# A change to a kernel

A Trainium2 kernel in Tile. Each change is traced through the code before it is run; then its result is given, and at the end why.

## The inputs

From the reference program:

~~~python
D_MODEL = 2048
BATCH = 1
SEQ = 256
DEPTH = 1
HEAD_DIM = 128
ATTN_HEADS = 8
ATTN_KV_HEADS = 2
ATTN_GROUP = ATTN_HEADS // ATTN_KV_HEADS
WINDOW = 128
ATTN_BLOCK = 128
N_BUCKETS = 32
MAX_DISTANCE = 128
DN_HEADS = 8
DN_KEY_DIM = 128
DN_VAL_DIM = 128
CONV_WIDTH = 5
DN_CHUNK = 64
MIX_WIDTH = ATTN_HEADS * HEAD_DIM + DN_HEADS * DN_VAL_DIM
PEER_HEADS = 8
PEER_NKEYS = 128
PEER_EXPERTS = PEER_NKEYS * PEER_NKEYS
PEER_QDIM = 256
PEER_HALF = PEER_QDIM // 2
PEER_TOPK = 16
PEER_BLOCK = 128
DEEPNORM_ALPHA = (2.0 * DEPTH) ** 0.25
DEEPNORM_BETA = (8.0 * DEPTH) ** -0.25
LN_EPS = 1e-5
RMS_EPS = 1e-6
SPLIT_SIZES = (ATTN_HEADS * HEAD_DIM, ATTN_KV_HEADS * HEAD_DIM, ATTN_KV_HEADS * HEAD_DIM,
               DN_HEADS * DN_KEY_DIM, DN_HEADS * DN_KEY_DIM, DN_HEADS * DN_VAL_DIM, DN_HEADS * DN_VAL_DIM,
               2 * DN_HEADS, 2 * DN_HEADS)
IN_WIDTH = int(sum(SPLIT_SIZES))
SPLIT_POINTS = tuple(int(c) for c in np.cumsum(SPLIT_SIZES)[:-1])
def setup_inputs(seed: int = 0) -> dict:
    key = jax.random.key(seed)
    ks = jax.random.split(key, 17)
    f32 = jnp.float32
    nrm = lambda k, shape, scale: jax.random.normal(k, shape, f32) * scale
    x = nrm(ks[0], (BATCH, SEQ, D_MODEL), 1.0)
    w_in = nrm(ks[1], (DEPTH, D_MODEL, IN_WIDTH), D_MODEL ** -0.5)
    conv_w = nrm(ks[2], (DEPTH, CONV_WIDTH, CONV_CH), CONV_WIDTH ** -0.5)
    a_log = jnp.log(jax.random.uniform(ks[3], (DEPTH, 2, DN_HEADS), f32, 1.0, 16.0))
    dt = jnp.exp(jax.random.uniform(ks[4], (DEPTH, 2, DN_HEADS), f32, math.log(1e-3), math.log(1e-1)))
    dt_bias = dt + jnp.log(-jnp.expm1(-dt))
    dn_norm_w = 1.0 + nrm(ks[5], (DEPTH, DN_VAL_DIM), 0.02)
    attn_sink = nrm(ks[6], (DEPTH, ATTN_HEADS), 0.5)
    rel_bias = nrm(ks[7], (N_BUCKETS, ATTN_HEADS), 0.5)
    w_out = nrm(ks[8], (DEPTH, MIX_WIDTH, D_MODEL), MIX_WIDTH ** -0.5 * DEEPNORM_BETA)
    ln1_g = 1.0 + nrm(ks[9], (DEPTH, D_MODEL), 0.02)
    ln1_b = nrm(ks[10], (DEPTH, D_MODEL), 0.02)
    peer_wq = nrm(ks[11], (DEPTH, D_MODEL, PEER_HEADS * PEER_QDIM), D_MODEL ** -0.5)
    peer_keys = nrm(ks[12], (DEPTH, 2, PEER_NKEYS, PEER_HALF), PEER_HALF ** -0.5)
    peer_u = nrm(ks[13], (DEPTH, PEER_EXPERTS, D_MODEL), D_MODEL ** -0.5)
    peer_v = nrm(ks[14], (DEPTH, PEER_EXPERTS, D_MODEL), DEEPNORM_BETA * PEER_HEADS ** -0.5)
    ln2_g = 1.0 + nrm(ks[15], (DEPTH, D_MODEL), 0.02)
    ln2_b = nrm(ks[16], (DEPTH, D_MODEL), 0.02)
    return {"x": x, "w_in": w_in, "conv_w": conv_w, "a_log": a_log, "dt_bias": dt_bias,
            "dn_norm_w": dn_norm_w, "attn_sink": attn_sink, "rel_bias": rel_bias, "w_out": w_out,
            "ln1_g": ln1_g, "ln1_b": ln1_b, "peer_wq": peer_wq, "peer_keys": peer_keys,
            "peer_u": peer_u, "peer_v": peer_v, "ln2_g": ln2_g, "ln2_b": ln2_b}
def setup_inputs(seed=0):
    import zlib
    import numpy as np
    out = dict(_drawn_inputs(seed))
    spreads = {}
    factors = {'dn_norm_w': 7.108, 'attn_sink': 41.436, 'ln2_g': 7.541, 'ln2_b': 7.966, 'rel_bias': 4.424}
    for name, (base, spread) in spreads.items():
        noise = np.random.default_rng([zlib.crc32(name.encode()), seed]).standard_normal(out[name].shape)
        drawn = base * np.exp(spread * noise) if base else spread * noise
        out[name] = __import__('jax').numpy.asarray(drawn.astype(out[name].dtype))
    for name, factor in factors.items():
        out[name] = (out[name] * factor).astype(out[name].dtype)
    return out
~~~

## The kernel

This version passes the check below. Parts that the changes do not touch are left out, as marked.

~~~python
from collections import deque
from contextlib import ExitStack
import numpy as np
import concourse.bass as bass
from concourse import mybir
F32 = mybir.dt.float32
F32R = mybir.dt.float32r
BF16 = mybir.dt.bfloat16
F16 = mybir.dt.float16
U32 = mybir.dt.uint32
I32 = mybir.dt.int32
AF = mybir.ActivationFunctionType
ALU = mybir.AluOpType
AX = mybir.AxisListType
PSUM = bass.MemoryType.PSUM
DRAM = bass.MemoryType.DRAM
P = 128
T = 256
TB = 2
D = 2048
# ... lines 21 to 24 left out
ALPHA = 2.0 ** 0.25
# ... lines 26 to 30 left out
NJ = 128
JH = 64
AHEAD = 200
# ... lines 34 to 38 left out
WARM = 12
WARM1 = 10
UP = 2
DECAYS = {(1, 1): (2, 3), (2, 1): (3, 4), (3, 1): (4, 5), (3, 4): (5, 6), (4, 1): (6, 8)}
EXPS = {(2, 4): (2, 4), (4, 4): (4, 8)}
DEEP = 8
LATE = 4
# ... lines 46 to 53 stand in the diff
    nc = tc.nc
    show = dbg or (lambda *_: None)
    ctx = ExitStack()
    with ctx:
        base = ctx.enter_context(tc.tile_pool(name="base", bufs=1))
        stm = ctx.enter_context(tc.tile_pool(name="stm", bufs=2))
        sml = ctx.enter_context(tc.tile_pool(name="sml", bufs=2))
        psum = ctx.enter_context(tc.tile_pool(name="psum", bufs=4, space=PSUM))
        dram = ctx.enter_context(tc.tile_pool(name="dram", bufs=1, space=DRAM))
# ... lines 63 to 66 left out
        def fps():
            turn[1] += turn[0]
            return (gps, sps)[turn[1] % 2]()
        def cps():
            t = psum.tile([P, 512], F32, tag="c", name="cps", bufs=4)
            return t
        def sps():
            t = psum.tile([P, 512], F32, tag="s", name="sps", bufs=2)
            return t
        def row(src):
            return bass.AP(tensor=src.tensor, offset=src.offset, ap=[[0, P], [1, D]])
        share = [128]
        depth = [stm, 4]
        def stream(src, w=512, into=None):
            n = src.shape[1]
            raw = stm.tile([P, 1024], F32, tag="raw", name="raw", bufs=3)
            nc.sync.dma_start(raw[:, :n], src)
            parts = []
            for c in range(0, n, w):
# ... lines 86 to 90 left out
                m = w - share[0]
                with tc.high_priority(offset=AHEAD):
                    nc.scalar.activation(hi[:, :w], raw[:, c:c + w], AF.Copy)
                    nc.vector.tensor_sub(lo[:, :m], raw[:, c:c + m], hi[:, :m].bitcast(F32))
                    if m < w:
                        nc.gpsimd.tensor_sub(lo[:, m:w], raw[:, c + m:c + w], hi[:, m:w].bitcast(F32))
                parts.append((hi, lo))
            return parts
        def stationary(src):
            for half in range(2):
                parts = stream(src[half])
                for k in range(8):
                    hi, lo = parts[k // 4]
                    c = slice(k % 4 * P, k % 4 * P + P)
                    yield half * 8 + k, hi[:, c], lo[:, c]
        def block(src, m2):
            ps = fps()
            for kt, hi, lo in stationary(src):
# ... lines 109 to 117 left out
        def pieces(src, m2):
            ps = fps()
            for kt, hi, lo in stationary(src):
                for i, (w, s) in enumerate(((hi, 0), (hi, 1), (lo, 0))):
# ... lines 122 to 126 left out
        def narrow(src, m2):
            gen = pieces(src, m2)
            while True:
                try:
                    next(gen)
                except StopIteration as e:
                    return e.value
        def w_out_mms(acc, parts, p, first, last, tbs=(0, 1)):
            for c, (hi, lo) in enumerate(parts):
                for tb in tbs:
                    r = slice(tb * P, tb * P + P)
                    for j, (n, w) in enumerate(((0, hi), (0, lo), (1, hi))):
                        nc.tensor.matmul(acc[tb], mix2[:, p * 2 + c, n, r], w, start=first and c + j == 0,
                                         stop=last and c == 1 and j == 2)
        def w_out_quarter(q, acc):
            for p in ORDER:
                w_out_mms(acc, stream(a["w_out"][q, p]), p, p == ORDER[0], p == ORDER[-1])
                yield
        def gather(ps, out):
            tmp = uw.tile([P, T], F32, tag="tmp", name="tmp")
            nc.scalar.activation(tmp, ps[:, T:], AF.Copy)
            nc.vector.tensor_add(out, ps[:, :T], tmp)
        ident = base.tile([P, P], F32)
        nc.gpsimd.dma_start(ident, a["c_ident"])
        mhalf = base.tile([P, 4], F32)
        nc.vector.memset(mhalf, -0.5)
        def scales(st):
# ... lines 154 to 160 left out
            nc.vector.scalar_tensor_tensor(nb, mv[:, 0:1], -1.0, rs, op0=ALU.mult, op1=ALU.mult)
            return rs, nb, mv[:, 0:1]
        mpool = ctx.enter_context(tc.tile_pool(name="mpool", bufs=1))
        x2 = mpool.tile([P, KT, 2, T], F32R, tag="m2", name="x2")
        hnat_d = dram.tile([T, D], F32)
        fd = dram.tile([AH, 511], F32)
        fw_d = dram.tile([AH, P, 512], F32)
        lsc = dram.tile([DH, 4, 4, 32, 32], F32)
        xsc = dram.tile([DH, 4, 4, 32, 32], F32)
        V = nc.vector
        G = nc.gpsimd
        with tc.tile_pool(name="mixp", bufs=1) as mixp:
            mix2 = mixp.tile([P, KT, 2, T], F32R)
            with tc.tile_pool(name="fc", bufs=1) as fc, tc.tile_pool(name="fw", bufs=2) as fw:
# ... lines 175 to 177 left out
                def load_x(k, n):
                    raw = big("xr").rearrange("p (k u) t -> p k (u t)", u=2)[:, :n]
                    nc.sync.dma_start(raw, a["xT"][:, k * T:(k + n) * T].rearrange("p (k t) -> p k t", t=T))
                    return k, n, raw
                def split_x(k, n, raw):
                    nc.scalar.activation(x2[:, k:k + n, 0], raw, AF.Copy)
                    nc.vector.tensor_sub(x2[:, k:k + n, 1], raw, x2[:, k:k + n, 0].bitcast(F32))
                rest = fw.tile([P, 512], BF16, tag="c2", name="rest", bufs=5)
                V.memset(rest, 0.0)
                pw = cps()
                for _ in range(WARM):
# ... lines 189 to 191 left out
                pav = [gps() for _ in range(TB)]
                share[0] = 0
                xs = [load_x(*XP[0])]
                for m, (k0, n) in enumerate(WAV):
# ... lines 196 to 198 left out
                    if m + 1 < len(XP):
                        xs.append(load_x(*XP[m + 1]))
                    for k, (hi, lo) in enumerate(parts):
                        kt = k0 + k
                        c = slice(0, 288)
                        for tb in range(TB):
                            r = slice(tb * P, tb * P + P)
# ... lines 206 to 209 left out
                for tb in range(TB):
                    V.tensor_copy(ba[:, tb], pav[tb][:, 256:288])
                    nc.scalar.activation(avs[:, tb].rearrange("p g d -> p (g d)"), pav[tb][:, :256], AF.Copy)
                share[0] = 128
# ... lines 214 to 217 left out
                cut = np.cumsum([0, 16, 16, 2 * P, 120, 3 * P, 1, AH])
                part = [cst[:, i:j] for i, j in zip(cut[:-1], cut[1:])]
                dtb, nea, nw, sink = part[0], part[1], part[5], part[6]
                negm, lvl = (part[i].rearrange("p (n i) -> p n i", i=P) for i in (2, 4))
                tri = fw.tile([P, 2, P], F32, tag="c2", name="tri", bufs=5)
                nc.gpsimd.dma_start(tri, a["c_tri"])
                cw = part[3].rearrange("p (n i) -> p n i", i=5)
# ... lines 225 to 235 left out
                b16 = lambda t: t[:, None, :].to_broadcast([P, TB, 16])
# ... lines 237 to 243 left out
                V.scalar_tensor_tensor(y, z, -1.0, z, op0=ALU.mult, op1=ALU.max)
# ... lines 245 to 274 left out
                def decay(h):
# ... lines 276 to 280 left out
                    for tb in range(TB):
                        for d in range(2):
                            m = tb * 2 + d
                            col = gc[:, tb, d * 8 + h:d * 8 + h + 1]
# ... lines 285 to 358 left out
                def substitute(h0):
                    hs = slice(h0, h0 + GROUP)
                    n = GROUP * 16
                    rows = lambda t: t[:n].rearrange("p m i -> p (m i)")
# ... lines 363 to 382 left out
                def chain(h):
                    kq, rv, brk = kqs[:, h], rvs[:, h], brks[:, h]
                    lt = lm[:, h]
                    flat = lambda t: t.rearrange("p m i -> p (m i)")
# ... lines 387 to 392 left out
                    def off(x, li):
                        pp = cps()
# ... lines 395 to 452 left out
                    ob = fw.tile([P, TB, P], F32, tag="t1", name="ob", bufs=8)
# ... lines 454 to 519 left out
                def attend(h, qa):
                    bias = fw.tile([P, 384], F32, tag="bias", name="bias")
                    nc.gpsimd.dma_start(bias, bass.AP(tensor=fw_d.tensor, offset=fw_d.offset + h * P * 512 + 127,
                                                      ap=[[511, P], [1, 384]]))
                    kv = h // 4
                    pss = sps()
# ... lines 526 to 529 left out
                    for qb in range(TB):
                        c0 = (1 - qb) * P
                        V.scalar_tensor_tensor(sc[:, qb], psv[:, qb], QK_SCALE, bias[:, c0:c0 + T],
                                               op0=ALU.mult, op1=ALU.add)
                    mx = fw.tile([P, TB], F32, tag="mx", name="mx")
                    V.reduce_max(mx, sc, axis=AX.X)
                    V.tensor_scalar(mx, mx, sink[:, h:h + 1], -1.0, op0=ALU.max, op1=ALU.mult)
# ... lines 537 to 544 left out
                    for qb in range(TB):
                        nc.scalar.activation(sc[:, qb], sc[:, qb], AF.Copy, scale=den[:, qb:qb + 1])
                    yield
                    ppt = sps()
# ... lines 549 to 553 left out
                    nc.scalar.activation(pt.rearrange("p k t -> p (k t)"), ppt, AF.Copy)
                    yield
                    po = sps()
                    for kb in range(2):
                        nc.tensor.matmul(po[:, :T], avs[:, kb, kv], pt[:, kb], start=kb == 0, stop=kb == 1)
                    nc.scalar.activation(mix2[:, h, 0], po[:, :T], AF.Copy)
                    V.tensor_sub(mix2[:, h, 1], po[:, :T], mix2[:, h, 0].bitcast(F32))
                    yield
                def pump(gen, n):
                    for _ in range(n):
                        next(gen, None)
                turn[0] = True
                preps = [prepare(h) for h in range(DH)]
                next(preps[0])
                pg = cps()
# ... lines 569 to 587 left out
                pgt = cps()
# ... lines 589 to 602 left out
                for h in range(DH + 1):
                    for n, i in enumerate((h, h, h - 1, h - 1, h)):
                        if 0 <= i < DH and (h or n):
                            next(preps[i], None)
# ... lines 607 to 612 left out
                share[0] = 256
                for h, n in enumerate((10, 6, 4, 3, 3, 2, 4)):
# ... lines 615 to 617 left out
                share[0] = 128
                def pairs():
                    for h in range(0, DH, 2):
                        for _ in zip(chain(h), chain(h + 1)):
# ... lines 622 to 627 left out
                def attention():
                    qa = yield from query_block(0)
                    for h in range(AH):
                        gen = attend(h, qa)
                        next(gen)
# ... lines 633 to 635 left out
                        for _ in gen:
                            yield
                for k, _ in enumerate(attention()):
# ... lines 639 to 646 left out
                for _ in chains:
                    pass
                pump(first, 8)
            show("mix2", mix2.bitcast(F32))
            with tc.tile_pool(name="lnp", bufs=1) as lnp:
                hx = lnp.tile([P, TB, D], F32)
# ... lines 653 to 656 left out
                accs += [[cps(), cps()], [cps(), cps()], [sps(), sps()]]
                st = [lnp.tile([P, 4, 6], F32, name=f"st{tb}") for tb in range(TB)]
                h2 = mpool.tile([P, KT, 2, T], F32R, tag="m2", name="h2")
                def drain(tb, q):
                    c = slice(q * 512, q * 512 + 512)
                    V.scalar_tensor_tensor(hx[:, tb, c], hx[:, tb, c], ALPHA, accs[q][tb], op0=ALU.mult, op1=ALU.add)
# ... lines 663 to 668 left out
                def norm1(tb):
                    if tb:
                        pw = sps()
# ... lines 672 to 674 left out
                    rs, nb, _ = scales(st[tb])
                    for q in range(4):
                        y = hx[:, tb, q * 512:q * 512 + 512]
                        nc.scalar.activation(y, y, AF.Identity, scale=rs, bias=nb)
                        pth = cps()
# ... lines 680 to 683 left out
                        for k in range(4):
                            kt = q * 4 + k
                            V.tensor_scalar(ht[:, k], pv4[:, k], gb1[:, 0, kt:kt + 1], gb1[:, 1, kt:kt + 1],
                                            op0=ALU.mult, op1=ALU.add)
                        o = lambda s: h2[:, q * 4:q * 4 + 4, s, tb * P:tb * P + P]
                        nc.scalar.activation(o(0), ht, AF.Copy)
                        V.tensor_sub(o(1), ht, o(0).bitcast(F32))
                    nc.gpsimd.dma_start(hnat_d[tb * P:tb * P + P], hx[:, tb])
                for _ in w_out_quarter(1, accs[1]):
                    pass
                drains(0)
                held = {}
                for n, _ in enumerate(w_out_quarter(2, accs[2])):
# ... lines 697 to 699 left out
                for tb in range(TB):
                    for n, p in enumerate(ORDER):
                        if p not in held:
                            held[p] = hold(p)
                        w_out_mms(accs[3], held[p], p, n == 0, n == 7, (tb,))
                    if tb == 0:
                        drains(2)
                    drain(tb, 3)
                    norm1(tb)
# ... lines 709 to 724 stand in the diff
        jt = up.tile([P, T], F16)
# ... lines 726 to 731 stand in the diff
        uw = rctx.enter_context(tc.tile_pool(name="uwr", bufs=2))
        rt = rctx.enter_context(tc.tile_pool(name="rt", bufs=2))
        keys = rt.tile([P, 2, P], F32, tag="keys", name="keys", bufs=1)
        nc.gpsimd.dma_start(keys, a["keysT"])
        rout = [[rt.tile([P, 8, 16], F32, tag=f"r{n}{tb}", name="rout", bufs=1) for n in "ijg"] for tb in range(TB)]
        scs = {}
        def q_block(h, part):
            qt = rt.tile([P, T], F32, tag="qt", name="qt", bufs=3)
            nc.scalar.activation(qt, narrow(a["wq"][h * 2 + part], h2), AF.Copy)
            return h, part, qt
        def score(h, part, qt):
            if part == 0:
                scs[h] = [cps(), None]
            pss = scs[h][0]
            for tb in range(TB):
                nc.tensor.matmul(pss[:, (tb * 2 + part) * P:(tb * 2 + part + 1) * P], qt[:, tb * P:tb * P + P],
                                 keys[:, part], start=True, stop=True)
            if part == 1:
                sc = rt.tile([P, TB, 2, P], F32, tag="sc", name="sc", bufs=8)
                nc.scalar.activation(sc.rearrange("p a b c -> p (a b c)"), pss, AF.Copy)
                scs[h][1] = sc
        def top16(src, val, idx, w):
            V.max(val[:, 0:8], src)
            V.max_index(idx[:, 0:8], val[:, 0:8], src)
            V.match_replace(w, val[:, 0:8], src, -3.0e38)
            V.max(val[:, 8:16], w)
            V.max_index(idx[:, 8:16], val[:, 8:16], w)
        def route(h):
            sc = scs[h][1]
            for tb in range(TB):
                sv = rt.tile([P, 2, 16], F32, tag="sv", name="sv")
                si = rt.tile([P, 2, 16], U32, tag="si", name="si")
                w = rt.tile([P, 256], F32, tag="w", name="w")
                for part in range(2):
                    top16(sc[:, tb, part], sv[:, part], si[:, part], w[:, :P])
                yield
                cd = rt.tile([P, 16, 16], F32, tag="cd", name="cd")
                V.tensor_add(cd, sv[:, 0, :, None].to_broadcast([P, 16, 16]),
                             sv[:, 1, None, :].to_broadcast([P, 16, 16]))
                ti = rt.tile([P, 3, 16], U32, tag="ti", name="ti")
                top16(cd.rearrange("p a b -> p (a b)"), rout[tb][2][:, h], ti[:, 0], w)
                V.tensor_single_scalar(ti[:, 1], ti[:, 0], 4, op=ALU.logical_shift_right)
                V.tensor_single_scalar(ti[:, 2], ti[:, 0], 15, op=ALU.bitwise_and)
                ab = rt.tile([P, 2, 16], F16, tag="ab", name="ab")
                V.tensor_copy(ab, ti[:, 1:3])
                sf = rt.tile([P, 2, 16], F16, tag="sf", name="sf")
                V.tensor_copy(sf, si)
                yield
                oh = rt.tile([P, 2, 16, 16], F16, tag="oh", name="oh")
                for part in range(2):
                    V.tensor_tensor(oh[:, part], ab[:, part, :, None].to_broadcast([P, 16, 16]), iota16,
                                    op=ALU.is_equal)
                    V.tensor_tensor(oh[:, part], oh[:, part], sf[:, part, None, :].to_broadcast([P, 16, 16]),
                                    op=ALU.mult)
                    V.tensor_reduce(rout[tb][part][:, h], oh[:, part], axis=AX.X, op=ALU.add)
                yield
        def gates(tb):
            gv = rout[tb][2]
            b8 = lambda x: x.to_broadcast([P, 8, 16])
            top = rt.tile([P, 8, 1], F32, tag="top", name="top")
            V.tensor_copy(top, gv[:, :, 0:1])
            V.tensor_tensor(gv, gv, b8(top), op=ALU.subtract)
            nc.scalar.activation(gv, gv, AF.Exp)
            sm = rt.tile([P, 8], F32, tag="sm", name="sm")
            V.tensor_reduce(sm, gv, axis=AX.X, op=ALU.add)
            V.reciprocal(sm, sm)
            V.tensor_tensor(gv, gv, b8(sm[:, :, None]), op=ALU.mult)
            show(f"ri{tb}", rout[tb][0])
            show(f"rj{tb}", rout[tb][1])
            show(f"rg{tb}", gv)
            pr = cps()
            for n in range(3):
                nc.tensor.transpose(pr[:, n * P:n * P + P], rout[tb][n].rearrange("p h s -> p (h s)"), ident)
            r = slice(tb * P, tb * P + P)
            V.tensor_copy(it[:, r], pr[:, 0:P])
            V.tensor_copy(jt[:, r], pr[:, P:2 * P])
# ... lines 808 to 821 stand in the diff
                gb = uw.tile([P, 2, 4, JH, 2], F16, tag="gb", name="gb")
                for n in range(2):
                    V.tensor_tensor(gb[:, n], ob, pair(gp[:, n, ts], JH), op=ALU.mult)
                for t in range(8):
                    for n in range(2):
# ... lines 827 to 833 stand in the diff
                else:
                    V.scalar_tensor_tensor(dst, pvw, 1 / GATE, dst, op0=ALU.mult, op1=ALU.mult)
                yield
        def u_block(j):
            if routing[0]:
                act = narrow(a["u"][j], h2)
            else:
                act = uw.tile([P, T], F32, tag="act", name="act")
# ... lines 842 to 877 stand in the diff
            pc = sps()
            nc.tensor.matmul(pc[:JH, 0:2], used, one, start=True, stop=True)
            cnt = up.tile([JH, 1], F32, tag="cnt", name="cnt")
            V.tensor_copy(cnt, pc[:JH, 0:1])
# ... lines 882 to 919 stand in the diff
            for c0 in range(0, D, m):
                if w["split"]:
                    hi = w["pool"].tile([P, m], F32R, tag="vhi", name="vhi", bufs=w["split"])
                    lo = w["pool"].tile([P, m], F32R, tag="vlo", name="vlo", bufs=w["split"])
                else:
                    hi = stm.tile([P, m], F32R, tag="hi", name="hi", bufs=4)
                    lo = stm.tile([P, m], F32R, tag="lo", name="lo", bufs=4)
                with tc.high_priority(offset=AHEAD):
                    nc.scalar.activation(hi, raw[:, c0:c0 + m], AF.Copy)
                    V.tensor_sub(lo, raw[:, c0:c0 + m], hi.bitcast(F32))
                for n in range(m // 512):
                    r = slice(n * 512, n * 512 + 512)
                    yield c0 // 512 + n, hi[:, r], lo[:, r]
        def add(out, wh, wl, parts, first, last):
            for n, hi, lo in parts:
                for i, (x, y) in enumerate(((wh, hi), (wh, lo), (wl, hi))):
                    nc.tensor.matmul(out[n], x, y, start=first and i == 0, stop=last and i == 2)
        kit = [None]
        def value_sum(h, tb, first, last):
            n = CAP // 2
            rows, parts, raws = {}, {}, {}
# ... lines 941 to 974 stand in the diff
        def blocks():
            last = None
            for h in range(8):
                for part in range(2):
                    q = q_block(h, part)
                    if last:
# ... lines 981 to 983 left out
            for j in range(NJ):
# ... lines 985 to 987 left out
                done[0] = j + 1
                yield
        done = [0]
        turn[:] = True, 0
        share[0] = 256
        work = blocks()
        next(work), next(work), next(work)
        depth[:] = deep, DEEP
        for h in range(8):
            for n, _ in enumerate(route(h)):
                if n != 3:
                    next(work)
        for tb in range(TB):
            gates(tb)
            next(work)
        rctx.close()
        routing[0] = False
        depth[:] = stm, 4
# ... lines 1006 to 1086 stand in the diff
        tail = mpool.tile([P, 4, D], F32, tag="m2", name="tail")
        st = [vw.tile([P, 4, 6], F32, name=f"st{tb}", bufs=1) for tb in range(TB)]
        def load_tail():
            for k in range(2):
                for n in range(2):
                    nc.sync.dma_start(tail[:, n], hnat_d[n * P:n * P + P]) if k == 0 else None
                    yield
                for n in range(2, 4):
                    nc.sync.dma_start(tail[:, n], row(a["ln2" if k else "ln1"][n - 2]))
                    yield
                if k == 0:
                    for n, op in ((2, ALU.mult), (3, ALU.add)):
                        for c in range(0, D, 1024):
                            nc.gpsimd.tensor_tensor(tail[:, 0:2, c:c + 1024], tail[:, 0:2, c:c + 1024],
                                                    tail[:, n:n + 1, c:c + 1024].to_broadcast([P, TB, 1024]), op=op)
                    for _ in range(16):
                        yield
        def finish_columns(tb, k, c0, c1, rs, nb, pool):
            y = tail[:, tb, c0:c1]
            g, b = tail[:, 2, c0:c1], tail[:, 3, c0:c1]
            if pool:
                nc.scalar.activation(y, y, AF.Identity, scale=rs, bias=nb[0])
                nc.gpsimd.tensor_tensor(y, y, g, op=ALU.mult)
                nc.gpsimd.tensor_tensor(y, y, b, op=ALU.add)
            else:
                V.scalar_tensor_tensor(y, y, nb[1], g, op0=ALU.subtract, op1=ALU.mult)
                V.scalar_tensor_tensor(y, y, rs, b, op0=ALU.mult, op1=ALU.add)
            (nc.scalar if k and pool else nc.sync).dma_start(a["out"][tb * P:tb * P + P, c0:c1], y)
        def combine(tb, scale):
            for n in range(4):
                y = tail[:, tb, n * 512:n * 512 + 512]
                if scale is not None:
                    V.scalar_tensor_tensor(y, y, scale, acc[tb][n], op0=ALU.mult, op1=ALU.add)
                yield V.bn_stats(st[tb][:, n], y)
        def finish_rows(tb, k, scale=ALPHA):
            for _ in combine(tb, scale):
                pass
# ... lines 1124 to 1126 left out
        over = up.tile([P, 1], I32, name="over")
        def any_over():
            most = up.tile([P, 1], F32, name="most")
            V.reduce_max(most, totals, axis=AX.X)
            V.tensor_single_scalar(over, most, CAP * P + 0.5, op=ALU.is_gt)
        def fallback():
            rv = nc.values_load(over[0:1, 0:1], min_val=0, max_val=1)
            with tc.If(rv > 0):
# ... lines 1135 to 1162 stand in the diff
        fallback()
def _masks():
    i = np.arange(P)
    r, c = i[:, None], i[None, :]
    f = np.float32
    tri = np.stack([r <= c, r >= c], 1).astype(f)
    neg = np.where(tri > 0, f(0), f(NEG)).astype(f)
    lvl = np.stack([((r // (2 * b) == c // (2 * b)) & (r // b > c // b)).astype(f) for b in (32, 64)]
                   + [(r // 32 == c // 32).astype(f)], 1)
    return tri, neg, lvl
def _bucket():
    oh = np.zeros((33, 511), np.float32)
    for n in range(511):
# ... lines 1176 to 1179 left out
        else:
            k = d if d < 8 else min(15, 8 + sum(d >= t for t in (12, 16, 23, 32, 46, 64, 91)))
# ... lines 1182 to 1186 left out
def layout(inputs):
    import ml_dtypes
    i = {k: np.asarray(v) for k, v in inputs.items()}
    x = i["x"].reshape(T, D)
    w = i["w_in"][0]
    tri, neg, lvl = _masks()
    row = lambda t: np.broadcast_to(t.reshape(1, -1), (P, t.size))
    consts = [row(i["dt_bias"]), row(i["a_log"]), neg,
              i["conv_w"][0].reshape(5, 24, P).transpose(2, 1, 0), lvl, i["dn_norm_w"], row(i["attn_sink"])]
    r = {
        "xT": x.reshape(T, KT, P).transpose(2, 1, 0).reshape(P, KT * T),
        "x": x,
        "wT": _blocks(np.concatenate([w[:, :1280], w[:, 1536:5632]], 1)),
        "w_av": np.concatenate([w[:, 1280:1536], w[:, 5632:]], 1).reshape(KT, P, 288).transpose(1, 0, 2)
                .reshape(P, KT * 288),
        "rel_bias": i["rel_bias"],
        "w_out": i["w_out"][0].reshape(KT // 2, 2, P, 4, 512).transpose(3, 0, 2, 1, 4).reshape(4, KT // 2, P, 1024),
        "ln1": np.stack([i["ln1_g"].reshape(D), i["ln1_b"].reshape(D)]),
        "ln1_gb": np.stack([i[n].reshape(KT, P).T for n in ("ln1_g", "ln1_b")], 1),
        "wq": _blocks(i["peer_wq"][0]),
        "keysT": i["peer_keys"][0].transpose(2, 0, 1),
# ... lines 1208 to 1214 stand in the diff
        "c_bucket": _bucket(),
        "c_tri": tri,
        "c_sel": np.tile(np.eye(32, dtype=np.float32), (3, 1)).astype(ml_dtypes.bfloat16),
        "c_iota": np.tile(np.arange(P, dtype=np.float32), (P, 1)).astype(np.float16),
    }
    return {k: np.ascontiguousarray(v) for k, v in r.items()}
def kernel(**inputs):
# ... lines 1222 to 1226 left out
    a = {k: nc.dram_tensor(k, v.shape, mybir.dt.from_np(v.dtype), kind="ExternalInput").ap()
         for k, v in arrays.items()}
    a["out"] = nc.dram_tensor("out", (T, D), F32, kind="ExternalOutput").ap()
# ... lines 1230 to 1232 left out
    return r.results[0]["out"].reshape(1, T, D)
~~~

## The check

Each version is built for the chip and then run in the instruction-level simulator with its race detector on. The run must end, and the outputs must be finite and agree with the reference within bounds. A version can fail by a data race, a semaphore race, a deadlock, NaN or inf, wrong values, a read of memory that it has not written, or a refusal by the build. The simulator fills memory that was never written with NaN and refuses most reads of bytes that still belong to an earlier tile. Tile gives a tile its slot at its first write; tiles of one tag take their slots in the order in which the code first writes them, while other ready work may be reordered; a deadlock over slots is found when the kernel is built.

## Change 1, to the kernel above

~~~diff
--- before.py
+++ after.py
@@ -46,8 +46,8 @@
 HOLD = 4
 CAP = 40
 NL = JH * P
-READY = 36
-MIX = 40
+READY = 27
+MIX = 29
 CUTS = [[(0, 512, 0), (1024, 1536, 1), (512, 1024, 0), (1536, 2048, 1)],
         [(1664, 2048, 1), (0, 640, 0), (640, 1280, 0), (1280, 1664, 0)]]
 def build(tc, a, dbg=None):
@@ -709,16 +709,14 @@
         show("hnat", hnat_d)
         up = ctx.enter_context(tc.tile_pool(name="up", bufs=1))
         slots = []
-        cell = lambda h, j, tb: slots[h][:, j, tb] if h else slots[0][tb][:, j]
+        cell = lambda h, j, tb: slots[1][:, tb, j] if h else slots[0][tb][:, j]
         strict = up.tile([P, P], F32)
         nc.gpsimd.dma_start(strict, a["c_strict"])
-        back = up.tile([P, JH], F32)
-        nc.gpsimd.dma_start(back, a["c_back"])
         one = up.tile([P, 2], F32)
         V.memset(one, 1.0)
-        places = [up.tile([P, TB, JH], U32, name=f"places{h}") for h in range(2)]
         totals = up.tile([P, 4], F32)
-        rows_d = [[dram.tile([NL, P + 1], F32, name=f"rows{h}{tb}") for tb in range(TB)] for h in range(2)]
+        ids = [[[up.tile([P, CAP], U32, name=f"id{n}{h}{tb}") for n in "vw"] for tb in range(TB)] for h in range(2)]
+        rows_d = [[dram.tile([NL + P, P], F32, name=f"rows{h}{tb}") for tb in range(TB)] for h in range(2)]
         iota = up.tile([P, P], F16)
         nc.gpsimd.dma_start(iota, a["c_iota"])
         it = up.tile([P, T], F16)
@@ -726,6 +724,13 @@
         gp = up.tile([P, 2, T], F16)
         twin = up.tile([P, P, 2], F16)
         V.tensor_copy(twin, iota[:, :, None].to_broadcast([P, P, 2]))
+        col = up.tile([P, 1], F32)
+        nc.gpsimd.dma_start(col, a["c_col"])
+        zero = up.tile([1, P], F32)
+        V.memset(zero, 0.0)
+        for h in range(2):
+            for tb in range(TB):
+                nc.gpsimd.dma_start(rows_d[h][tb][NL:NL + 1], zero)
         iota16 = iota[:, None, :16].to_broadcast([P, 16, 16])
         rctx = ExitStack()
         deep = rctx.enter_context(tc.tile_pool(name="deep", bufs=1))
@@ -808,14 +813,17 @@
             pg = pr[:, 2 * P:3 * P]
             V.tensor_scalar_mul(gp[:, 0, r], pg, GATE)
             V.scalar_tensor_tensor(gp[:, 1, r], pg, GATE, gp[:, 0, r], op0=ALU.mult, op1=ALU.subtract)
+        pair = lambda x, n: x.rearrange("p (g u) -> p g u", u=2)[:, :, None, :].to_broadcast([P, 4, n, 2])
+        def one_hot(x):
+            t = uw.tile([P, 4, P, 2], F16, tag="oa", name="oa", bufs=1)
+            V.tensor_tensor(t, twin[:, None].to_broadcast([P, 4, P, 2]), pair(x, P), op=ALU.is_equal)
+            return t
         def spread(stage):
             j0 = JH if stage else 0
             for t0 in range(0, T, 8):
                 pgm = cps()
-                pair = lambda x, n: x.rearrange("p (g u) -> p g u", u=2)[:, :, None, :].to_broadcast([P, 4, n, 2])
                 ts = slice(t0, t0 + 8)
-                oa = uw.tile([P, 4, P, 2], F16, tag="oa", name="oa", bufs=1)
-                V.tensor_tensor(oa, twin[:, None].to_broadcast([P, 4, P, 2]), pair(it[:, ts], P), op=ALU.is_equal)
+                oa = one_hot(it[:, ts])
                 ob = uw.tile([P, 4, JH, 2], F16, tag="obb", name="obb")
                 V.tensor_tensor(ob, twin[:, None, j0:j0 + JH].to_broadcast([P, 4, JH, 2]), pair(jt[:, ts], JH),
                                 op=ALU.is_equal)
@@ -827,7 +835,7 @@
                         nc.tensor.matmul(pgm[:, t * JH:t * JH + JH], oa[:, t // 2, :, t % 2],
                                          gb[:, n, t // 2, :, t % 2], start=n == 0, stop=n == 1)
                 c = slice(t0 % P, t0 % P + 8)
-                dst = slots[1][:, :, t0 // P, c] if stage else slots[0][t0 // P][:, :, c]
+                dst = slots[1][:, t0 // P, :, c] if stage else slots[0][t0 // P][:, :, c]
                 pvw = pgm.rearrange("p (t j) -> p j t", t=8)
                 if stage:
                     nc.scalar.activation(dst, pvw, AF.Copy, scale=1 / GATE)
@@ -842,36 +850,21 @@
                 gather(block(a["u"][j], h2), act)
             if j < JH:
                 for tb in range(TB):
-                    nc.scalar.activation(cell(0, j, tb)[:, :P], act[:, tb * P:tb * P + P], AF.Gelu)
+                    nc.scalar.activation(cell(0, j, tb), act[:, tb * P:tb * P + P], AF.Gelu)
             else:
                 nc.scalar.activation(act, act, AF.Gelu)
-                both = slots[1][:, j - JH, :, :P]
+                both = slots[1][:, :, j - JH]
                 (V if light[0] else nc.gpsimd).tensor_tensor(both, both, act.rearrange("p (b t) -> p b t", b=TB),
                                                             op=ALU.mult)
-                for tb in range(TB):
-                    todo[2].append((1, tb, j - JH))
         light = [False]
         routing = [True]
-        todo = [deque(), deque(), deque()]
-        def number(t, h, n):
-            nc.gpsimd.iota(t.bitcast(I32), [[1, JH], [0, n]] if n > 1 else [[1, JH]], base=h * JH,
-                           channel_multiplier=NJ)
-        def place(h, tb, j):
-            d = nc.gpsimd.indirect_dma_start(
-                out=rows_d[h][tb], out_offset=bass.IndirectOffsetOnAxis(ap=places[h][:, tb, j:j + 1], axis=0),
-                in_=cell(h, j, tb), in_offset=None)
-            tc.declare_no_dep(d.ins, group=f"rows{h}{tb}", reason="each row of a list is written once")
-            tc.add_to_no_dep_group(f"rows{h}{tb}", d.ins)
-        def send(n, kinds=(0, 1, 2)):
-            for _ in range(n):
-                q = next((todo[k] for k in kinds if todo[k]), None)
-                if q is None:
-                    return
-                place(*q.popleft())
+        def send(h, tb, j0, j1):
+            src = slots[1][:, tb, j0:j1] if h else slots[0][tb][:, j0:j1]
+            nc.gpsimd.dma_start(rows_d[h][tb][:NL].rearrange("(i j) t -> i j t", j=JH)[:, j0:j1], src)
         def positions(h, tb):
             used = up.tile([P, JH], F32, tag="used", name="used")
             for j0 in range(0, JH, 8):
-                src = slots[1][:, j0:j0 + 8, tb, :P] if h else slots[0][tb][:, j0:j0 + 8, :P]
+                src = slots[1][:, tb, j0:j0 + 8] if h else slots[0][tb][:, j0:j0 + 8]
                 V.tensor_reduce(used[:, j0:j0 + 8], src, axis=AX.X, op=ALU.max, apply_absolute_value=True)
                 yield
             V.tensor_single_scalar(used, used, 0.0, op=ALU.not_equal)
@@ -882,38 +875,72 @@
             pp = sps()
             nc.tensor.matmul(pp[:, :JH], strict, used, start=True, stop=False)
             nc.tensor.matmul(pp[:, :JH], cnt.to_broadcast([JH, P]), strict[:JH, :JH], start=False, stop=True)
-            gap = up.tile([P, JH], F32, tag="gap", name="gap")
-            V.scalar_tensor_tensor(gap, used, 1.0, back, op0=ALU.subtract, op1=ALU.mult)
-            V.tensor_tensor(places[h][:, tb], pp[:, :JH], gap, op=ALU.subtract)
-            n = h * 2 + tb
+            V.tensor_scalar(used, used, 1.0, -4.0 * NL, op0=ALU.subtract, op1=ALU.mult)
+            rank = up.tile([P, 3, JH], U32, tag="rank", name="rank")
+            V.tensor_tensor(rank[:, 0], pp[:, :JH], used, op=ALU.add)
             pt = sps()
             nc.tensor.matmul(pt[:, 0:2], cnt.to_broadcast([JH, P]), one[:JH], start=True, stop=True)
+            n = h * 2 + tb
             V.tensor_copy(totals[:, n:n + 1], pt[:, 0:1])
+            V.tensor_single_scalar(rank[:, 1], rank[:, 0], 127, op=ALU.bitwise_and)
+            V.tensor_single_scalar(rank[:, 2], rank[:, 0], 7, op=ALU.logical_shift_right)
+            part = up.tile([P, 2, JH], F16, tag="part", name="part")
+            V.tensor_copy(part, rank[:, 1:3])
+            yield
+            got = up.tile([P, 2, CAP], F32, tag="got", name="got")
+            for j0 in range(0, JH, 8):
+                js = slice(j0, j0 + 8)
+                oa = one_hot(part[:, 0, js])
+                rc = uw.tile([P, 3, 4, CAP, 2], F16, tag="rc", name="rc", bufs=1)
+                V.tensor_tensor(rc[:, 0], twin[:, None, :CAP].to_broadcast([P, 4, CAP, 2]), pair(part[:, 1, js], CAP),
+                                op=ALU.is_equal)
+                V.tensor_scalar_mul(rc[:, 1], rc[:, 0], col)
+                V.tensor_tensor(rc[:, 2], rc[:, 0], pair(iota[:, js], CAP), op=ALU.mult)
+                pi = sps()
+                for t in range(8):
+                    nc.tensor.matmul(pi[:, :2 * CAP], oa[:, t // 2, :, t % 2], rc[:, 1:3, t // 2, :, t % 2],
+                                     start=t == 0, stop=t == 7)
+                flat = got.rearrange("p n c -> p (n c)")
+                if j0:
+                    V.tensor_add(flat, pi[:, :2 * CAP], flat)
+                else:
+                    V.tensor_copy(flat, pi[:, :2 * CAP])
+                yield
+            none = up.tile([P, CAP], F32, tag="none", name="none")
+            V.tensor_single_scalar(none, got[:, 0], 0.0, op=ALU.is_equal)
+            V.tensor_scalar(got[:, 1], got[:, 1], 1.0, float(h * JH - P), op0=ALU.mult, op1=ALU.add)
+            w = up.tile([P, CAP], F32, tag="wid", name="wid")
+            V.scalar_tensor_tensor(w, got[:, 0], float(P), got[:, 1], op0=ALU.mult, op1=ALU.add)
+            V.tensor_scalar_max(ids[h][tb][0], w, 0.0)
+            V.scalar_tensor_tensor(w, got[:, 0], float(JH), got[:, 1], op0=ALU.mult, op1=ALU.add)
+            V.tensor_scalar_add(w, w, float(P - JH - h * JH))
+            V.scalar_tensor_tensor(ids[h][tb][1], none, float(NL + JH), w, op0=ALU.mult, op1=ALU.add)
             yield
         sctx = [ctx.enter_context(ExitStack()) for _ in range(2)]
         slots.append([None, None])
         for tb in (1, 0):
-            t = sctx[1 - tb].enter_context(tc.tile_pool(name=f"sp0{tb}", bufs=1, side="right")).tile(
-                [P, JH, P + 1], F32, name=f"slots0{tb}")
-            number(t[:, :, P], 0, 1)
-            slots[0][tb] = t
+            slots[0][tb] = sctx[1 - tb].enter_context(tc.tile_pool(name=f"sp0{tb}", bufs=1, side="right")).tile(
+                [P, JH, P], F32, name=f"slots0{tb}")
         acc = [None, None]
         experts = a["v"]
-        def rows_of(w, src, n):
-            t = w["pool"].tile([P, 2, P + 1], F32, tag="w", name="w", bufs=3)
-            nc.sync.dma_start(t[:, :n], src.rearrange("(c p) d -> p c d", p=P))
+        def rows_of(w, h, tb, k):
+            t = w["pool"].tile([P, 2, P], F32, tag="w", name="w")
+            for c in range(2):
+                nc.gpsimd.indirect_dma_start(
+                    out=t[:, c], out_offset=None, in_=rows_d[h][tb],
+                    in_offset=bass.IndirectOffsetOnAxis(ap=ids[h][tb][1][:, k * 2 + c:k * 2 + c + 1], axis=0))
             return t
         def row_parts(w, t, n):
             wh = w["pool"].tile([P, 2, P], F32R, tag="wh", name="wh")
             wl = w["pool"].tile([P, 2, P], F32R, tag="wl", name="wl")
-            nc.scalar.activation(wh[:, :n], t[:, :n, :P], AF.Copy)
-            V.tensor_sub(wl[:, :n], t[:, :n, :P], wh[:, :n].bitcast(F32))
+            nc.scalar.activation(wh[:, :n], t[:, :n], AF.Copy)
+            V.tensor_sub(wl[:, :n], t[:, :n], wh[:, :n].bitcast(F32))
             return wh, wl
-        def fetch(w, t, c):
+        def fetch(w, h, tb, c):
             raw = w["pool"].tile([P, D], F32, tag="vraw", name="vraw", bufs=w["raw"])
             nc.gpsimd.indirect_dma_start(
                 out=raw, out_offset=None, in_=experts,
-                in_offset=bass.IndirectOffsetOnAxis(ap=t[:, c, P:P + 1].bitcast(U32), axis=0))
+                in_offset=bass.IndirectOffsetOnAxis(ap=ids[h][tb][0][:, c:c + 1], axis=0))
             return raw
         def halves(w, raw):
             m = w["cols"]
@@ -941,34 +968,28 @@
             def load(k):
                 if k < n:
                     with tc.high_priority(offset=AHEAD):
-                        rows[k] = kit[0], rows_of(kit[0], rows_d[h][tb][k * 2 * P:(k * 2 + 2) * P], 2)
-            def get(c):
-                if c < CAP:
-                    with tc.high_priority(offset=AHEAD):
-                        w, t = rows[c // 2]
-                        raws[c] = w, fetch(w, t, c % 2)
+                        rows[k] = kit[0], rows_of(kit[0], h, tb, k)
             def cut(k):
                 if k < n:
-                    w, t = rows[k]
+                    w, t = rows.pop(k)
                     parts[k] = row_parts(w, t, 2)
             def top_up(c):
-                while c < CAP and c // 2 in rows and sum(w is rows[c // 2][0] for w, _ in raws.values()) < (
-                        rows[c // 2][0]["raw"] - 1):
-                    get(c)
+                while c < CAP and sum(w is kit[0] for w, _ in raws.values()) < kit[0]["raw"] - 1:
+                    with tc.high_priority(offset=AHEAD):
+                        raws[c] = kit[0], fetch(kit[0], h, tb, c)
                     c += 1
                 return c
-            for k in range(3):
-                load(k)
+            upto = top_up(0)
+            load(0)
+            load(1)
             yield
-            upto = top_up(0)
             cut(0)
-            yield
             for c in range(CAP):
                 w, raw = raws.pop(c)
                 upto = top_up(upto)
                 if c % 2 == 0:
                     cut(c // 2 + 1)
-                    load(c // 2 + 3)
+                    load(c // 2 + 2)
                 wh, wl = parts[c // 2]
                 add(acc[tb], wh[:, c % 2], wl[:, c % 2], halves(w, raw), first and c == 0, last and c == CAP - 1)
                 yield
@@ -1006,81 +1027,62 @@
         uctx = ExitStack()
         uw = uctx.enter_context(tc.tile_pool(name="uw", bufs=2))
         sp1 = uctx.enter_context(tc.tile_pool(name="sp1", bufs=1))
-        t = sp1.tile([P, JH, TB, P + 1], F32, name="slots1")
-        number(t[:, :, :, P], 1, TB)
-        slots.append(t)
-        share[0] = 128
+        slots.append(sp1.tile([P, TB, JH, P], F32, name="slots1"))
+        share[0] = 256
         extra = []
         def more(n):
-            for _ in range(n):
-                for g in extra:
-                    next(g, None)
+            while n and extra:
+                if next(extra[0], True):
+                    extra.pop(0)
+                else:
+                    n -= 1
         for n, _ in enumerate(spread(1)):
-            if done[0] < JH:
-                next(work)
-                more(1)
-            if n % 16 == 15:
-                extra.append(positions(1, n // 16))
+            next(work)
+            more(1)
+            if n == 15:
+                extra.append(positions(1, 0))
         while done[0] < JH:
             next(work)
             more(1)
-        share[0] = 0
+        more(JH)
         sp = spread(0)
+        steps = 0
         vs = va = None
         for b in range(NJ - JH):
             next(work)
-            if b < 16 or 20 <= b < 36:
-                next(sp)
-            if b < 16:
-                more(1)
-            if b == 15:
-                more(JH // 8)
-                extra.append(positions(0, 0))
-            if 16 <= b < 20:
+            for _ in range((b + 1) * 4 // 3 - b * 4 // 3):
+                if next(sp, True) is None:
+                    steps += 1
+                    if steps % 16 == 0:
+                        tb = steps // 16 - 1
+                        for j0 in range(0, JH, 16):
+                            send(0, tb, j0, j0 + 16)
+                        extra.append(positions(0, tb))
+            more(2)
+            if b == 24:
+                extra.append(positions(1, 1))
+            if b % 8 == 1 and b > 8:
+                for tb in range(TB):
+                    send(1, tb, b - 9, b - 1)
+            if b == READY:
                 light[0] = True
-                more(2)
-            if b == 19:
-                more(2)
-                todo[0].extend((0, 0, j) for j in range(JH))
-            if b == 35:
-                for _ in sp:
-                    pass
-                extra.append(positions(0, 1))
-            if 36 <= b < 40:
-                more(2)
-            if b == 39:
-                more(2)
-                todo[1].extend((0, 1, j) for j in range(JH))
-            if 8 <= b < 20:
-                send(3)
-            elif b == 36:
-                send(JH, (0,))
-            elif b >= 20:
-                send(4)
-            if b == READY:
+                share[0] = 128
                 sctx[1].close()
                 vs = sctx[1].enter_context(tc.tile_pool(name="vs", bufs=2, side="right"))
                 kit[0] = dict(pool=vs, raw=3, split=0, cols=512)
+                acc[0] = [cps() for _ in range(4)]
                 va = value_sum(0, 0, True, False)
                 next(va)
-            if b == READY + 2:
-                next(va)
-                acc[0] = [cps() for _ in range(4)]
             if b >= MIX:
                 next(va)
-                if b % 2:
+                if b % 8 == 0:
                     next(va)
+        for tb in range(TB):
+            send(1, tb, JH - 8, JH)
+        more(JH)
+        for _ in va:
+            pass
         acc[1] = [gps(), gps(), sps(), sps()]
-        assert not todo[0] and not todo[1]
-        vb = value_sum(0, 1, True, False)
-        for n, _ in enumerate(va):
-            send(2)
-            if n in (1, 3):
-                next(vb)
-        assert not todo[1]
-        for n in range(CAP):
-            next(vb)
-            send(1 + n // (CAP - 1) * JH)
         uctx.close()
         vw = ctx.enter_context(tc.tile_pool(name="vw", bufs=2))
         kit[0] = dict(pool=vw, raw=4, split=3, cols=1024)
@@ -1135,28 +1137,36 @@
                 for _ in load_tail():
                     pass
                 for tb in range(TB):
-                    for _ in combine(tb, ALPHA):
+                    y = tail[:, tb]
+                    V.tensor_scalar_mul(y, y, ALPHA)
+                    for h in range(2):
+                        with tc.For_i(0, JH, 1) as j:
+                            w = kit[0]
+                            t = w["pool"].tile([P, 2, P], F32, tag="w", name="w")
+                            nc.sync.dma_start(t[:, 0:1], rows_d[h][tb][:NL].rearrange("(i j) t -> i j t", j=JH)[
+                                :, bass.ds(j, 1)])
+                            raw = w["pool"].tile([P, D], F32, tag="vraw", name="vraw", bufs=w["raw"])
+                            nc.sync.dma_start(raw.rearrange("p (o d) -> p o d", o=1),
+                                              experts.rearrange("(i j) d -> i j d", j=NJ)[
+                                                  :, h * JH:h * JH + JH][:, bass.ds(j, 1)])
+                            wh, wl = row_parts(w, t, 1)
+                            add(acc[tb], wh[:, 0], wl[:, 0], halves(w, raw), True, True)
+                            for n in range(4):
+                                z = tail[:, tb, n * 512:n * 512 + 512]
+                                V.tensor_add(z, z, acc[tb][n])
+                    for _ in combine(tb, None):
                         pass
-                    for h in range(2):
-                        with tc.For_i(CAP * P, NL, P) as c:
-                            t = rows_of(kit[0], rows_d[h][tb][bass.ds(c, P)], 1)
-                            wh, wl = row_parts(kit[0], t, 1)
-                            raw = fetch(kit[0], t, 0)
-                            add(acc[tb], wh[:, 0], wl[:, 0], halves(kit[0], raw), True, True)
-                            for n in range(4):
-                                y = tail[:, tb, n * 512:n * 512 + 512]
-                                V.tensor_add(y, y, acc[tb][n])
                 for k, tb in enumerate((1, 0)):
                     finish_rows(tb, k, None)
         tails = load_tail()
         def tick(gen):
             for _ in gen:
                 next(tails, None)
-        tick(vb)
+        tick(value_sum(0, 1, True, False))
         tick(value_sum(1, 1, False, True))
         any_over()
         vc = value_sum(1, 0, False, True)
-        next(vc), next(vc)
+        next(vc)
         finish_rows(1, 0)
         tick(vc)
         finish_rows(0, 1)
@@ -1208,7 +1218,7 @@
         "u": i["peer_u"][0].reshape(P, NJ, 2, KT // 2, P).transpose(1, 2, 4, 3, 0).reshape(NJ, 2, P, 1024),
         "v": i["peer_v"][0],
         "c_strict": np.triu(np.ones((P, P), np.float32), 1),
-        "c_back": (NL - 1 - np.arange(JH)[None, :] * P - np.arange(P)[:, None]).astype(np.float32),
+        "c_col": np.arange(1, P + 1, dtype=np.float32)[:, None],
         "ln2": np.stack([i["ln2_g"].reshape(D), i["ln2_b"].reshape(D)]),
         "c_ident": np.eye(P, dtype=np.float32),
         "consts": np.concatenate([t.reshape(P, -1) for t in consts], 1),
~~~

### Trace

1. The diff, hunk by hunk.
 - Constants: `READY` 36 to 27, `MIX` 40 to 29.
 - Setup: `cell` takes a `[tb, j]` layout. `back` and `places` go. Eight `ids` tiles `[P, CAP]` U32 come in. `rows_d` becomes `[NL + P, P]`. `col`, `zero` and four DMAs to row `NL` are added.
 - `spread`: `pair` and `one_hot` (tag `oa`) are hoisted, and `slots[1]` is `[P, TB, JH, P]`.
 - `u_block` and sends: the indirect scatters and `todo` queues go. Plain strided `send` DMAs replace them.
 - `positions`: new tags `rank`, `part`, `got`, `none`, `wid` in `up`, tag `rc` in `uw`, and PSUM `pi` from `sps`.
 - Slots: 128 columns instead of 129.
 - `rows_of` and `fetch`: indirect gathers by `ids`. `w` drops to two buffers.
 - `value_sum`: row loads run two ahead.
 - Main loop: a new schedule for `spread(0)`, `send`, `positions`, and the `vs` pool.
 - Fallback: a walk over every j. Layout: `c_col` replaces `c_back`.

2. Rank arithmetic. NL = 64 * 128 = 8192. An unused cell gets (0 - 1) * -32768 = 32768, so `rank >> 7` is at least 256. `twin[:CAP]` ends at 39, so it never matches. The largest quotient is about 320, exact in F16. A used cell adds zero and keeps its prefix count. Does a list position collect more than one cell? Used ranks are distinct, so `got` receives one `col` = i + 1 and one j, and the eight eight-column groups are summed by `V.tensor_add(flat, pi[:, :2 * CAP], flat)`. That instruction has only one PSUM input, within the PSUM rule of the Trainium skill.

3. Index arithmetic. For h = 1, i = 3, j = 5, `got[:, 1]` becomes 5 + 64 - 128 = -59. The expert index is 4 * 128 - 59 = 453 = 3 * 128 + 69, correct. The row index is 4 * 64 - 59 + (128 - 64 - 64) = 197 = 3 * 64 + 5, correct. For an empty position the expert value is -64, clamped to 0. The row value is 0 - 64 + 0 + 8256 = 8192 = NL. That row has a writer: `nc.gpsimd.dma_start(rows_d[h][tb][NL:NL + 1], zero)`. Rows above NL are unwritten, and no index names them.

4. Work before the main loop. The calls after `work = blocks()` are 3 + 24 + 2 = 29. The nested query loops contain 16 iterations, so with one yield each about 13 u-blocks are done. Left-out lines hide the exact placement. Adding 32 in `spread(1)` gives about 45, below JH = 64, so no block multiplies an unspread `slots[1]`. `positions` has 8 + 1 + 8 + 1 = 18 yields. The job appended at n = 15 is finished before the following `more(JH)`.

5. Main loop. The total of `spread(0)` steps after trip b is (b + 1) * 4 // 3. It reaches 16 at b = 11 and 32 at b = 23. At b = 11, `send(0, 0, ...)` covers columns 0 to 63 in four pieces, and `positions(0, 0)` is appended. Two calls a trip complete its 18 yields at b = 19, with the exhausted generator popped at b = 20. READY = 27 comes later, so `ids[0][0]` and `rows_d[0][0]` have writers before `value_sum(0, 0)`. `sctx[1]` owns `slots[0][0]`, whose last readers were issued already.

6. Half 1 sends. At b = 17 the call is `send(1, tb, 8, 16)`. Is 0 to 8 lost? The condition `b % 8 == 1 and b > 8` first holds at b = 9, giving `send(1, tb, 0, 8)`. At b = 57 it gives 48 to 56, and the tail call gives 56 to 64. All columns are sent after their multiplication. `positions(1, 1)` waits behind `positions(0, 1)` and is drained by `more(JH)`.

7. Value loop. `top_up(0)` fetches raws 0 and 1 for `raw=3`. At c = 0 one is popped and raw 2 fetched, three tiles for three buffers. Row tiles 0 and 1 fill both `w` buffers. `cut(0)` reads tile 0 before `load(2)` needs its slot. The main loop calls `va` once at READY, 35 times from 29 to 63, and four more times at 32, 40, 48 and 56: 40 of 41 yields. `for _ in va` drains the rest while `kit[0]` is still `vs`.

8. PSUM. `acc[0]`, requested at b = 27, takes all four `c` buffers at its first writes, at b = 29. The last `spread` step was at b = 23, and `positions` uses `sps`. `acc[1]` is taken after `more(JH)`, so no `positions` tile competes. Suspicion closed.

9. Space of the `vs` pool: raw 3 * 8192 = 24576, `w` 2048, `wh` 2048, `wl` 2048, together 30720. The freed slot pool is 64 * 128 * 4 = 32768. It fits.

10. Space with both slot halves live. Does the growth in `up` and `uw` fit during `spread(1)`? `sctx[0]`, `sctx[1]`, `uw`, `sp1`, `up`, `mpool`, `stm` and `base` are open together. Bytes per partition:
 - `mpool`: 16 * 2 * 256 * 4 = 32768.
 - `stm`: raw 3 * 4096 = 12288, hi and lo 8 * 2048 = 16384, so 28672.
 - `base`: `ident` 512, `mhalf` padded to 32, so 544.
 - Slots half 0: 2 * 32768 = 65536. Slots half 1: 2 * 64 * 128 * 4 = 65536.
 - `up`: strict 512, one 32, totals 32, ids 8 * 160 = 1280, iota 256, it 512, jt 512, gp 1024, twin 512, col 32, zero 512, used 256, cnt 32, rank 768, part 256, got 320, none 160, wid 160, over 32, most 32. Sum 7232. `zero` has one partition, but its bytes are reserved on all.
 - `uw`: tmp 2048, act 2048, oa 2048, obb 2 * 1024 = 2048, gb 2 * 2048 = 4096, rc 3 * 4 * 40 * 2 * 2 = 1920. Sum 14208.

11. Total: 32768 + 28672 + 544 + 65536 + 65536 + 7232 + 14208 = 214496. The Trainium skill's SBUF page gives 224 KiB active less 16 KiB of DMA-descriptor scratch, about 208 KiB, which is 212992. The excess is 1504 bytes before `sml` or any left-out tile is counted.

12. Is the sum itself wrong? The passing version under the same count has slots of 132096 and `up` smaller by 3488 - 1536 = 1952, which is 5280. Its `uw` lacks `rc`, 12288. Its total is 32768 + 28672 + 544 + 132096 + 5280 + 12288 = 211648, which leaves 1344 bytes. The count agrees with that version building. The change adds 1952 + 1920 - 1024 = 2848, more than that room. Could the peak be avoided by an early close? `sctx[1].close()` stands at b = 27, after `sp1` and `uw` opened and `spread(1)` ran. `rctx.close()` came earlier and its pools are not counted.

13. Remaining place: the fallback. It reads `rows_d[:NL]` at row i * 64 + j and experts at i * 128 + h * 64 + j, a matching pair. `y` is scaled by ALPHA once, then sums are added, and `combine(tb, None)` only takes statistics. Nothing wrong shows.

14. Weighing. The arithmetic, the schedule and the slot order close. The one fault found is space: the live pools need at least 214496 bytes a partition against about 208 KiB, met while the kernel is being built and the same on every schedule. The remaining doubt is the exact usable limit, since the margin is 1.5 KB. The forecast is a refusal for lack of SBUF space.

Verdict before the run: the build refuses it (chance of passing: 14 in 100).

### Result

The version was refused by the build.

~~~text
ValueError: Not enough space for pool "sp1" with 64 kb per partition, max_allocated=0 in MemoryType.SB. There was 62.125 kb per partition left
  Pool allocated at kernel.py:1029
  line 1241, in kernel: build(tc, a)
  line 57, in build: with ctx:
~~~

## Trying a fix

Steps 10 to 12 found this fault. Pool `sp1` needs 64 kb and 62.125 kb is left, 1920 bytes short: 1504 by the count of step 11, part of the rest likely `sml`. Halving `gb` in `uw` frees 2048 bytes and keeps the new `rc` and the lists.

~~~diff
--- before.py
+++ after.py
@@ -828,5 +828,5 @@
                 V.tensor_tensor(ob, twin[:, None, j0:j0 + JH].to_broadcast([P, 4, JH, 2]), pair(jt[:, ts], JH),
                                 op=ALU.is_equal)
-                gb = uw.tile([P, 2, 4, JH, 2], F16, tag="gb", name="gb")
+                gb = uw.tile([P, 2, 4, JH, 2], F16, tag="gb", name="gb", bufs=1)
                 for n in range(2):
                     V.tensor_tensor(gb[:, n], ob, pair(gp[:, n, ts], JH), op=ALU.mult)
~~~

One `gb` buffer leaves 64.125 kb for `sp1`, 128 bytes over its need. The next `gb` write waits for the matmuls that read the previous one; `oa` already works that way, so no cycle over slots arises. `vs` needs 30720 bytes of the 32768 freed, and `vw` fits where `uw` and `sp1` stood. The main risk is a second fault in the new index gathers or schedule that the refusal hid. Chance of passing: 77 in 100.

The patched version passed the check.

The pass confirms the cause and the forecast: one `gb` buffer frees 2048 bytes, the pools fit with 128 to spare, and the gathers and schedule hid no second fault under the check. The patch cures the fault. It gives up the overlap of writing the next `gb` while matmuls read the last. That `sml` holds part of the rest stays likely, since its tiles are left out; the patched version was not run on a chip.

## Why change 1 failed

All pools open together have to fit in one partition; the rule comes from the build's own message. Before the change the same pools fitted with 928 bytes to spare: net growth is 1952 in `up` plus 1920 in `uw` for `rc`, less 1024 for the narrower slots, 2848 in all. The spare room protected those lines, and nothing in the new code replaces it.

On a chip. The build refuses this version, so no program exists and nothing reaches a chip.

The trace in hindsight. Steps 10 to 12 decided the case by adding the pools open beside `sp1`, and they hold. Some statements of other steps are false.

Step 4, "3 + 24 + 2 = 29": `route` yields three times for each of two `tb`, and `n != 3` leaves five calls a head, so 3 + 40 + 2 = 45. With one yield for each of the 16 query iterations, which rests on left-out lines, 29 u-blocks are then done, not "about 13", and 61 after `spread(1)`, not "about 45". That is still below 64.

The 1344 bytes of step 12 are right under its own count; the room that the message implies is 928. The other 416 bytes stand in tiles that the step did not count, or the usable limit is below 212992.

Step 6, `positions(1, 1)` "is drained by `more(JH)`": two calls a trip bring `positions(0, 1)` to its last yield at b = 31 and `positions(1, 1)` at b = 40, inside the loop, so the last `more(JH)` finds nothing left. The order is safe either way.

The doubt over the margin is settled by the shortage, though the message does not print the limit itself. The ranks, the slot order and the send schedule, which the refusal kept from running, passed the check in the patched version.

To carry over. When a change adds tiles or tags to pools that stay open beside a large one, sum bytes times buffers for all pools live at that point, because shrinking the large tile may not pay for the small ones. Near the limit, find which tags could do with one buffer fewer or share a slot.
